# State-space layer, sparse attention and two feed-forward blocks for 256 tokens

A Trainium2 kernel in raw Bass, and a series of changes to it. Each change is traced through the code, then its result is given.

The kernel streams weights in units of up to eight 128-column blocks through a ring of four slots: the sync engine loads `raw`, the scalar engine rounds it into `w_hi`, the vector engine writes the remainder to `w_lo`, and the tensor engine multiplies both by the activations. Each output tile collects its main product in the first half of a PSUM bank and a correction in the second; `take_cross` copies the correction out and the vector engine adds the two. Semaphores `raw_landed`, `unit_rounded`, `unit_split`, `unit_used`, `cross_copied` and `tile_out` count units and tiles, and their thresholds order the ring and the banks. The phases are a state-space layer, a feed-forward block, attention over four key groups with a compressed branch, and a second feed-forward block, each starting from a normalised residual. Attention for each group but the last runs inside the loop that projects the next group's queries.

## The inputs

The reference program's inputs, by name, type and shape:

~~~text
x: float32 [1, 256, 2048]
mix_norm: float32 [2, 2048]
ffn_norm: float32 [2, 2048]
ssm_w_in: float32 [1, 2048, 10304]
ssm_conv_w: float32 [1, 4, 6144]
ssm_conv_b: float32 [1, 6144]
ssm_dt_bias: float32 [1, 64]
ssm_a_log: float32 [1, 64]
ssm_d: float32 [1, 64]
ssm_norm: float32 [1, 4096]
ssm_w_out: float32 [1, 4096, 2048]
nsa_w_in: float32 [1, 2048, 5168]
nsa_q_norm: float32 [1, 128]
nsa_k_norm: float32 [1, 128]
nsa_cmp_pos: float32 [1, 32, 128]
nsa_cmp_k_w1: float32 [1, 4096, 256]
nsa_cmp_k_w2: float32 [1, 256, 128]
nsa_cmp_v_w1: float32 [1, 4096, 256]
nsa_cmp_v_w2: float32 [1, 256, 128]
nsa_w_out: float32 [1, 2048, 2048]
gdn_w_in: float32 [0, 2048, 12352]
gdn_conv_w: float32 [0, 4, 8192]
gdn_a_log: float32 [0, 32]
gdn_dt_bias: float32 [0, 32]
gdn_norm: float32 [0, 128]
gdn_w_out: float32 [0, 4096, 2048]
sgu_w_in: float32 [0, 2048, 8192]
sgu_norm: float32 [0, 4096]
sgu_w_s: float32 [0, 16, 128, 128]
sgu_b_s: float32 [0, 16, 128]
sgu_w_out: float32 [0, 4096, 2048]
ffn_w_gu: float32 [2, 2048, 11264]
ffn_conv_w: float32 [2, 3, 5632]
ffn_conv_b: float32 [2, 5632]
ffn_w_down: float32 [2, 5632, 2048]
~~~

## The kernel

This version passes the check below. Parts that the changes do not touch are left out, as marked.

~~~python
from contextlib import ExitStack
import numpy as np
import concourse.bass as bass
from concourse import mybir
P = 128
T = 256
L = 128
D_TILES = 2048 // P
RING = 4
UNIT = 8
WARM = 16
EPS = 1e-6
GROUPS = 8
GH = 8
HD = 64
XT_G = 4
HEADS = GROUPS * GH
S_TILES = XT_G * GROUPS
FFN_TILES = 5632 // P
KVG = 4
HPG = 4
NCMP = T // 16 - 1
CMP_L = 32
CMP_N = 2 * KVG * NCMP
KVS_ORDER = [0, 1, 2, 3, 8, 9, 10, 11, 4, 5, 6, 7, 12, 13, 14, 15]
CMP_GAPS = [3, 4, 5, 5, 6, 7, 8, 8, 9, 10, 11, 11, 12, 13, 14, 14]
FOLD_BANK = [2, 6]
NEG = -1e30
FLOOR = -1e20
F32 = mybir.dt.float32
F32R = mybir.dt.float32r
ACT = mybir.ActivationFunctionType
ALU = mybir.AluOpType
AX = mybir.AxisListType
UNITS_OF = {16: [8, 8], 32: [8, 8, 8, 8], 44: [8, 7, 7, 8, 7, 7]}
CONST = {}
# ... lines 37 to 43 left out
N_CONST = _at
# ... lines 45 to 62 left out
    def plan(self, i):
        return self.first_order if isinstance(i, int) and i == 0 else self.order
    def ends(self, i):
        return {v: k for v, (k, c) in enumerate(self.plan(i)) if c == len(self.cuts) - 1}
# ... lines 67 to 80 left out
    def ends(self, i):
        return {v: k for v, (k, c) in enumerate(self.order) if k is not None and c == 1}
    def source(self, v):
        k, c = self.order[v]
        n = UNIT * P
        if k is None:
            part = slice(c % 8 * n // 2, (c % 8 + 1) * n // 2)
            return self.inner[c // 8 * 2:c // 8 * 2 + 2, :, part].rearrange("m p n -> p m n")
        return self.dram[self.tile_order[k], :, c * n:(c + 1) * n]
def trunk(nc, x_in, consts_in, head_in, w_ssm_in, w_ssm_out, w_gu0, w_gu1, w_down0, w_down1, w_nsa_in,
# ... lines 91 to 107 left out
    with ctx:
        def sb(name, shape, dt=F32, on=None):
            return (on or ctx).enter_context(nc.sbuf_tensor(name, shape, dt))
        def sem(name):
            return ctx.enter_context(nc.semaphore(name))
# ... lines 113 to 119 left out
        ident = sb("ident", [P, P])
        eps = sb("eps", [P, 2])
        cross = sb("cross", [P, 2, T])
        ssq = sb("ssq", [P, T])
        rstd = sb("rstd", [P, T])
        psq = sb("psq", [P, T])
        def col(name, i=0):
            a = CONST[name] + i
            return cst[:, a:a + 1]
        with ExitStack() as st:
            with ExitStack() as st2:
                xsq = [sb(f"xsq{c}", [P, 4, T], F32, st2) for c in range(4)]
                xg = [sb(f"xg{c}", [P, 4, T], F32, st2) for c in range(4)]
# ... lines 133 to 192 left out
        ps = [ctx.enter_context(nc.psum_tensor(f"ps{i}", [P, 2 * T], F32)) for i in range(8)]
        def bank(p, i, k):
            if p.first_banks and isinstance(i, int) and i == 0:
                return ps[p.first_banks[k]]
            return ps[p.banks[k % len(p.banks)]]
        cum_dram = nc.dram_tensor("cum_scratch", (HEADS, T), F32, kind="Internal").ap()
# ... lines 199 to 208 left out
        resid_step = sem("resid_step")
        xsq_ready, xg_ready = sem("xsq_ready"), sem("xg_ready")
        xy_ready = sem("xy_ready")
        sq_formed, ssq_step = sem("sq_formed"), sem("ssq_step")
        ssum_done, std_ready, rstd_ready = sem("ssum_done"), sem("std_ready"), sem("rstd_ready")
        xn_rounded, xn_ready = sem("xn_rounded"), sem("xn_ready")
        raw_sum = sem("raw_sum")
        out_stored = sem("out_stored")
        dt_abs, dt_exp, dt_step = sem("dt_abs"), sem("dt_exp"), sem("dt_step")
        a_exp, cum_ready, ncum_ready = sem("a_exp"), sem("cum_ready"), sem("ncum_ready")
        wend_ready, cum_stored, tk_formed, tk_ready = sem("wend_ready"), sem("cum_stored"), sem("tk_formed"), sem("tk_ready")
        pad_set, conv_begun, conv_tap, conv_act = sem("pad_set"), sem("conv_begun"), sem("conv_tap"), sem("conv_act")
        z_act = sem("z_act")
# ... lines 222 to 260 left out
        XN_READY = [4, 4 + D_TILES, 4 + 2 * D_TILES, 4 + 3 * D_TILES]
        def norm_weight(n, m):
            at = CONST["ffn_norm" if n % 2 else "mix_norm"] + n // 2 * D_TILES
            return cst[:, bass.ds(m + at, 1)]
        EARLY_UNITS, LATE_UNITS = [0, 1, 4, 7], [4, 5, 6, 7]
        def is_body(i, n):
            return isinstance(i, int) and i == n
        OPENING = [(0, 0), (1, 0), (0, 1), (1, 1)]
        def q_bodies(eng, body, attend):
            body(0)
            body(1)
            with eng.Fori(2, KVG) as g:
                body(g)
            for v in range(8):
                attend(KVG - 1, v)
        block = ctx.enter_context(nc.Block())
        @block.sync
        def _(sp):
            def load(p):
                def body(i):
                    for v in range(p.body):
                        w = p.unit0 + v + i * p.body
                        slot = (p.unit0 + v) % RING
                        if not isinstance(w, int) or w >= RING:
                            sp.wait_ge(unit_split, w - RING + 1)
                        if p is ph["kvs"]:
                            dst = raw[:, slot] if p.order[v][0] is not None else raw[:, slot].rearrange("p (m n) -> p m n", m=2)
                            sp.dma_start(dst, p.source(v)).then_inc(raw_landed[slot], 16)
                            continue
                        k, c = p.plan(i)[v]
                        if is_body(w, 1) or is_body(w, 2):
                            k, c = OPENING[w][0] - p.first, OPENING[w][1]
                        m = i * p.per_body + (k + p.first)
                        c0, n = sum(p.cuts[:c]), p.sizes[v]
                        sp.dma_start(raw[:, slot, 0:n * P], p.dram[m, :, c0 * P:(c0 + n) * P]).then_inc(raw_landed[slot], 16)
                loop(sp, 0, p.n, body)
            for c in range(4):
                sp.dma_start(resid[:, 4 * c:4 * c + 4], x_in[:, 4 * c:4 * c + 4]).then_inc(x_landed[c], 16)
# ... lines 299 to 304 left out
            loop(sp, 0, D_TILES, store)
            sp.wait_ge(out_stored, 16 * D_TILES)
        @block.scalar
        def _(act):
            act.dma_start(cst[:, 0:D_TILES], consts_in[:, 0:D_TILES]).then_inc(gains_landed, 16)
            act.wait_ge(eps_set, 1)
            act.activation(rstd[:, 0:2], eps[:], ACT.Sqrt)
            def round_unit(c, n, i=0, step=0):
                if not n:
                    return
                w, slot = c + i * step, c % RING
                act.wait_ge(raw_landed[slot], (c // RING + 1) * 16 + i * (step * 16 // RING))
                if c >= RING:
                    act.wait_ge(unit_used, w - RING + 1)
                act.activation(w_hi[:, slot, 0:n * P], raw[:, slot, 0:n * P], ACT.Copy).then_inc(unit_rounded, 1)
            def take_cross(p, i, k, n=T):
                t = p.tile0 + k + i * p.per_body
                end = 2 if p is ph["dt"] else next(v for v, ended in p.ends(i).items() if ended == k)
                act.wait_ge(unit_used, p.unit0 + end + 1 + i * p.body)
                if p.bank_age > 2 or p.first_banks:
                    act.wait_ge(tile_out, t - 1)
                act.activation(cross[:, (p.tile0 + k) % 2, 0:n], bank(p, i, k)[:, n:2 * n], ACT.Copy).then_inc(cross_copied, 1)
            def stream_std(n):
                act.wait_ge(ssum_done, n + 1)
                act.activation(rstd[:], ps[2][:, 0:T], ACT.Sqrt, scale=1.0 / (D_TILES * P), bias=eps[:, 0:1]).then_inc(std_ready, 1)
            for c in range(4):
                act.wait_ge(x_landed[c], 16)
                act.activation(xsq[c][:], resid[:, 4 * c:4 * c + 4], ACT.Square).then_inc(xsq_ready, 1)
            act.dma_start(cst[:, D_TILES:N_CONST], consts_in[:, D_TILES:N_CONST]).then_inc(consts_landed, 16)
            act.dma_start(hc[:], head_in).then_inc(consts_landed, 16)
            for w in range(2):
# ... lines 336 to 339 left out
            for k in range(4):
                act.wait_ge(xy_ready, k + 1)
                act.activation(xn[:, 4 * k:4 * k + 4, 0:T], xy[k][:], ACT.Copy).then_inc(xn_rounded, 1)
            act.wait_ge(consts_landed, 32)
            def dt_body(i, nxt):
                p = ph["dt"]
                round_unit(p.unit0 + RING, nxt[0])
                round_unit(p.unit0 + RING + 1, nxt[1])
                take_cross(p, 0, 0)
                act.activation(hc[:, 1:2], hc[:, 1:2], ACT.Exp).then_inc(a_exp, 1)
                act.wait_ge(tile_out, 1)
                act.activation(wcum[0:HEADS, 1], wcum[0:HEADS, 0], ACT.Abs).then_inc(dt_abs, 1)
                act.wait_ge(dt_abs, 1)
                act.activation(wcum[0:HEADS, 1], wcum[0:HEADS, 1], ACT.Exp, scale=-1.0).then_inc(dt_exp, 1)
# ... lines 354 to 378 left out
            DECAY_HEADS = (range(0, 2), range(2, 5), range(5, 8))
# ... lines 380 to 425 left out
            DECAY_ENDS = 5
            SCAN_ACT = ((1, scan_sbt), (3, scan_ecum), (3, lambda g: scan_decay(g, 0)), (4, lambda g: scan_decay(g, 1)),
# ... lines 428 to 442 left out
                def body(i, nxt):
                    for v in range(p.body):
                        if not (p is ph["nsa_out"] and is_body(i, 0) and v < RING):
                            round_unit(p.unit0 + RING + v, nxt[v], i, p.body)
                        if n < 4 and v == 0 and not is_body(i, 0):
                            weighted(n, i * p.per_body - 1, p)
                        if n < 4 and v - 1 in p.ends(i):
                            weighted(n, i * p.per_body + p.ends(i)[v - 1], p)
                        if v in p.ends(i):
                            take_cross(p, i, p.ends(i)[v])
                        if p is ph["ssm_out"] and is_body(i, 0):
                            last_scan_step(v)
# ... lines 455 to 458 left out
                def body(j, nxt):
                    jj = j + l * FFN_TILES
                    gate_at = 2 if is_body(j, 0) else 1
                    for v in range(4):
                        round_unit(p_gu.unit0 + RING + v, nxt[v], j, 4)
                        if v == gate_at and is_body(j, 0):
                            stream_std(1 + 2 * l)
                        if v == gate_at:
                            take_cross(p_gu, j, 0)
                        if v == gate_at + 1:
                            act.wait_ge(tile_out, p_gu.tile0 + 1 + 2 * j)
                            act.wait_ge(gate_act, jj)
                            act.activation(gcv[:], gpad[:, 2:2 + T], ACT.Identity,
                                           scale=cst[:, bass.ds(j * 3 + (CONST["ffn_conv_w"] + 3 * l * FFN_TILES + 2), 1)],
                                           bias=cst[:, bass.ds(j + (CONST["ffn_conv_b"] + l * FFN_TILES), 1)]).then_inc(gconv_begun, 1)
                        if v == 3:
                            act.wait_ge(gtap, jj * 2 + 2)
                            act.wait_ge(h_formed, jj)
                            act.activation(gact[:], gcv[:], ACT.Silu).then_inc(gate_act, 1)
                        if v == 3:
                            take_cross(p_gu, j, 1)
                            act.wait_ge(h_formed, jj + 1)
                            act.activation(hid[:, bass.ds(j, 1), 0:T], up[:].rearrange("p (o t) -> p o t", o=1), ACT.Copy).then_inc(hid_rounded, 1)
# ... lines 482 to 485 left out
            def plain_tiles(p, body_extra=None):
                def body(i, nxt):
                    for v in range(p.body):
                        round_unit(p.unit0 + RING + v, nxt[v], i, p.body)
                        if v == 2 and p is ph["kvc"] and is_body(i, 0):
                            stream_std(2)
                        if v in p.ends(i):
                            take_cross(p, i, p.ends(i)[v])
                bodies(act, p, body)
# ... lines 495 to 499 left out
            def cin_round(i):
                act.wait_ge(cin_formed, i + 1)
                act.activation(cin[i][:, 0:CMP_L * CMP_N].rearrange("p (l n) -> p l n", l=CMP_L)[:, :, 0:KVG * NCMP],
                               cin_f[i].rearrange("p l g n -> p l (g n)"), ACT.Copy).then_inc(cin_rounded, 1)
            def key_square(n):
                act.wait_ge(cin_ready, 2)
                act.wait_ge(tile_out, ph["kvs"].tile0 + 2 * n + 2)
                act.activation(ksq[n].rearrange("p (a t) -> p a t", a=2), keys[n], ACT.Square).then_inc(ksq_ready, 1)
            def key_std():
                act.wait_ge(kss_done, 1)
# ... lines 510 to 520 left out
                act.activation(kvt[:, g].rearrange("p a d -> p (a d)"), ps[2 + g][:], ACT.Copy).then_inc(vt_ready, 1)
            p = ph["kvs"]
            steps = {4: lambda: key_square(0), 5: lambda: key_square(1), 8: lambda: key_square(2), 9: lambda: key_square(3),
                     10: lambda: cmp_silu(0), 11: key_std}
            for v in range(p.body):
                round_unit(p.unit0 + RING + v, UNIT)
                if v in (4, 8):
                    cin_round(v // 4 - 1)
                if v in p.ends(0):
                    take_cross(p, 0, p.ends(0)[v])
                    if p.ends(0)[v] in steps:
                        steps[p.ends(0)[v]]()
                for i in range(2):
                    if v == p.inner_at[8 * i + 7]:
# ... lines 535 to 552 left out
            def attend(G, v):
                if v == 0:
                    act.wait_ge(qss_done, G + 1)
                    act.wait_ge(exp_done, HPG * G)
                    act.activation(rq[:], ps[6][:, 0:2 * HPG].rearrange("p (c h) -> p c h", c=2), ACT.Sqrt,
                                   bias=eps[:, 1:2]).then_inc(qstd_ready, 1)
                if 3 <= v <= 6:
                    pt0_copy(G, v - 3)
                if 1 <= v <= 4:
                    exps(G, v - 1)
                if v >= 5:
                    o_round(G, v - 5)
                if v == 7:
                    o_round(G, 3)
# ... lines 567 to 591 left out
                    round_unit(ph["nsa_out"].unit0 + RING + LATE_UNITS.index(v), UNIT)
            q_bodies(act, q_body, last_attend)
            out_tiles(ph["nsa_out"], 3)
            ffn(1, ph["gu1"], ph["down1"])
        @block.tensor
        def _(pe):
            def gemm_unit(p, i, v, x, n=T):
                k, cut = p.plan(i)[v]
                k0, slot = sum(p.cuts[:cut]), (p.unit0 + v) % RING
                t = p.tile0 + k
                acc = bank(p, i, k)
                before = p.bank_age
                if p.first_banks and is_body(i, 1):
                    pe.wait_ge(tile_out, p.tile0)
                elif cut == 0 and not (p.first_banks and is_body(i, 0)) and (not isinstance(i, int) or t + i * p.per_body >= before):
                    pe.wait_ge(tile_out, t - before + 1 + i * p.per_body)
                pe.wait_ge(unit_split, p.unit0 + v + 1 + i * p.body)
                blocks(acc, x, range(k0, k0 + p.sizes[v]), slot, p.blocks, n)
            def blocks(acc, x, kbs, slot, n_blocks, n=T, quarters=False):
                for b, kb in enumerate(kbs):
                    cols = slice(b * P, (b + 1) * P)
                    if quarters and kb % 4 == 0:
                        pe.wait_ge(xn_ready, kb // 4 + 1)
                    pe.matmul(acc[:, n:2 * n], w_lo[:, slot, cols], x[:, kb, 0:n], start=(kb == 0), stop=False, skip_group_check=True)
                    mm = pe.matmul(acc[:, 0:2 * n], w_hi[:, slot, cols], x[:, kb, 0:2 * n], start=False, stop=(kb == n_blocks - 1),
                                   skip_group_check=True)
                mm.then_inc(unit_used, 1)
            def cmp_unit(p, v, u):
                i, slot = u // 8, (p.unit0 + v) % RING
                if u % 8 == 0:
                    pe.wait_ge(cin_ready, i + 1)
                    pe.wait_ge(cmp_copied, i)
                pe.wait_ge(unit_split, p.unit0 + v + 1)
                acc = ps[7][0:CMP_N, 0:T].rearrange("p (m n) -> p m n", m=2)
                for b in range(4):
                    l = u % 8 * 4 + b
                    rows = cin[i][:, l * CMP_N:(l + 1) * CMP_N]
                    hi, lo = (w[:, slot].rearrange("p (m n) -> p m n", m=2)[:, :, b * P:(b + 1) * P] for w in (w_hi, w_lo))
                    pe.matmul(acc, rows, hi, start=(l == 0), stop=False)
                    mm = pe.matmul(acc, rows, lo, start=False, stop=(l == CMP_L - 1))
                mm.then_inc(unit_used, 1)
            def cmp_fold(i):
                pe.wait_ge(fold_set, 1)
# ... lines 635 to 637 left out
                for f in range(2):
                    mm = pe.matmul(ps[FOLD_BANK[i]][:, f * KVG * NCMP:(f + 1) * KVG * NCMP], halves[i][:, f * P:(f + 1) * P],
                                   fold[0:CMP_N], start=True, stop=True)
                mm.then_inc(cmp_folded, 1)
            def stream_norm(n):
                pe.wait_ge(ssq_step, D_TILES * n)
                pe.matmul(ps[2][:, 0:T], ones[:], ssq[:], start=True, stop=True).then_inc(ssum_done, 1)
            def gemm_first(n, p):
                second = [c for k, c in p.plan(0)].index(1)
                for v in range(p.body):
                    if v == 0:
                        pe.wait_ge(xn_ready, XN_READY[n] - D_TILES // 2)
                    if v == second:
                        pe.wait_ge(xn_ready, XN_READY[n])
                    gemm_unit(p, 0, v, xn)
                    if v == second:
                        stream_norm(n)
            def gemm(p, x, first=0, n=T):
                def body(i):
                    for v in range(p.body):
                        gemm_unit(p, i, v, x, n)
                loop(pe, first, p.n, body)
# ... lines 660 to 662 left out
            for c in range(4):
                pe.wait_ge(xsq_ready, c + 1)
                for m in range(4):
                    mm = pe.matmul(ps[2][:, 0:T], ones[:], xsq[c][:, m], start=(c + m == 0), stop=(c + m == 6))
            mm.then_inc(ssum_done, 1)
            for m in range(2 * WARM):
                pe.matmul(ps[3][:, 0:P], ones[:], ones[:], start=True, stop=True)
            for w, (m, c) in enumerate(OPENING):
                p = ph["ssm" if m else "dt"]
                pe.wait_ge(unit_split, w + 1)
                blocks(bank(p, 0, 0), xn, range(8 * c, 8 * c + 8), w, p.blocks, quarters=(m == 0))
            pe.wait_ge(ident_set, 1)
            def turn_dt():
                pe.wait_ge(ncum_ready, 1)
                pe.wait_ge(wend_ready, 1)
                for a, src in enumerate((wcum[0:HEADS, 4, 0], wcum[0:HEADS, 4, 1], wcum[0:HEADS, 6, 0], wcum[0:HEADS, 6, 1],
                                         wcum[0:HEADS, 7, 0])):
                    mm = pe.transpose(ps[3][:, a * HEADS:(a + 1) * HEADS], src, ident[0:HEADS, 0:HEADS])
                mm.then_inc(tk_formed, 1)
            def scan_turn(g):
                pe.wait_ge(conv_act, 6 * g + 6)
# ... lines 684 to 693 left out
            def scan_state(g):
                pe.wait_ge(xw_ready, g + 1)
                pe.wait_ge(sbt_ready, g + 1)
                pe.matmul(ps[4][:], sbt[:, 2 * L:3 * L], xw[:], start=True, stop=True).then_inc(state_done, 1)
            def scan_y(g):
                pe.wait_ge(w_ready, g + 1)
                pe.wait_ge(state_ready, g + 1)
                pe.wait_ge(cex_ready, g + 1)
                for h in range(GH):
# ... lines 703 to 706 left out
                    mm = pe.matmul(y[:, L:T], xw[:, xh], cex[:, h], start=False, stop=True)
                mm.then_inc(y_done, 1)
            def scan_sumsq(g):
                pe.wait_ge(sq_summed, g + 1)
                pe.matmul(ps[4][:, 0:T], ones[:], xdt[:, 0, 0:T], start=True, stop=True).then_inc(gss_done, 1)
            p = ph["ssm"]
            SCAN_PE = ((0, scan_turn), (4, scan_state), (9, scan_y), (14, scan_sumsq))
            def ssm_body(g, scan=True):
                for v in range(0 if scan else 2, p.body):
                    gemm_unit(p, g, v, xn)
                    if scan:
                        for at, stage in SCAN_PE:
                            if at == v:
                                stage(g - 1)
                    elif v == 12:
                        turn_dt()
            ssm_body(0, scan=False)
            loop(pe, 1, p.n, ssm_body)
            p = ph["ssm_out"]
            for v in range(p.body):
                if v == 6:
# ... lines 728 to 734 left out
            gemm(p, y_ssm, first=1)
            def spacer(at, x):
                pe.matmul(ps[at][:, 0:T], ones[:], x, start=True, stop=True)
            def ffn(l, p_gu, p_down):
                gemm_first(1 + 2 * l, p_gu)
                for j in (1, 2):
                    for v in range(p_gu.body):
                        gemm_unit(p_gu, j, v, xn)
                spacer(3, ssq[:])
                gemm(p_gu, xn, first=3)
                for v in range(p_down.body):
                    k, c = p_down.plan(0)[v]
                    if k == 0:
                        pe.wait_ge(hid_ready, l * FFN_TILES + sum(p_down.cuts[:c + 1]))
                    gemm_unit(p_down, 0, v, hid)
                gemm(p_down, hid, first=1)
# ... lines 751 to 754 left out
            def key_sums():
                pe.wait_ge(ksq_ready, 4)
                for a in range(4 * KVG):
                    mm = pe.matmul(ps[6][:, a:a + 1], ksq[a // 4][:, (a % 4) * L:(a % 4 + 1) * L], ones[:, 0:1], start=True, stop=True)
                mm.then_inc(kss_done, 1)
            def key_scales():
                pe.wait_ge(kdiag_ready, 2)
                pe.wait_ge(chid_ready, 1)
                for n in range(4):
                    pe.matmul(ps[2 + n][:], ones[:], kdiag[:, 4 * n:4 * n + 4], start=True, stop=True).then_inc(kbc_done, 1)
            def turn_values(g):
                pe.wait_ge(tile_out, ph["kvs"].tile0 + 12 + g + 1)
                pe.wait_ge(k_ready, g + 1)
                for a in range(4):
                    tile = (12, 20)[a // 2] + g
                    mm = pe.transpose(ps[2 + g][:, a * P:(a + 1) * P], kv[:, tile, (a % 2) * L:(a % 2 + 1) * L], ident[:])
                mm.then_inc(vt_done, 1)
            p = ph["kvs"]
            steps = {9: lambda: cmp_fold(0), 10: key_sums, 13: key_scales}
# ... lines 774 to 782 left out
            def compressed():
                pe.wait_ge(w2_landed, 16)
                pe.wait_ge(chid_ready, 2)
                for m in range(2):
                    mm = pe.matmul(ps[6][:, 0:KVG * NCMP], w2[:, m], chid[:, m], start=(m == 0), stop=(m == 1))
                mm.then_inc(kcmp_done, 1)
                for g in range(KVG):
                    for m in range(2):
                        mm = pe.matmul(ps[7][0:NCMP, g * P:(g + 1) * P], chid[:, 2 + m, g * NCMP:(g + 1) * NCMP], w2[:, 2 + m],
                                       start=(m == 0), stop=(m == 1))
                mm.then_inc(vcmp_done, 1)
            def turn_gates():
                pe.wait_ge(gexp_ready, 1)
                pe.wait_ge(vcmp_out, 1)
                for c in range(2):
                    mm = pe.transpose(ps[7][:, c * 48:(c + 1) * 48], gate[0:48, c * L:(c + 1) * L], ident[0:48, 0:48])
                mm.then_inc(gt_done, 1)
            kvf, kcf = kv[:].rearrange("p a t -> p (a t)"), kc[:].rearrange("p g n -> p (g n)")
            def query_sums(G):
                pe.wait_ge(qsq_ready, HPG * (G + 1))
                pe.wait_ge(pt0_ready, HPG * G)
                for h in range(HPG):
                    for c in range(2):
                        a = c * HPG + h
                        mm = pe.matmul(ps[6][:, a:a + 1], qsq[:, h, c * L:(c + 1) * L], ones[:, 0:1], start=True, stop=True)
                mm.then_inc(qss_done, 1)
            def scores(G, h):
                pe.wait_ge(masked, G * HPG + h)
# ... lines 811 to 815 left out
                mm = pe.matmul(ps[3][:, L:3 * L], q_st[:, h, L:T], kvf[:, bass.ds((G + 16) * T, T)], start=True, stop=True)
                mm.then_inc(scores_done, 1)
            def turn_probs(G, h):
                u = h % 3
# ... lines 820 to 839 left out
            def attend(G, v):
                if 3 <= v <= 6:
                    turn_probs(G, v - 3)
                if v < 4:
                    scores(G, v)
                if v == 0:
                    query_sums(G)
                if v >= 4:
                    outputs(G, v - 4)
            def q_body(g):
                if is_body(g, 1):
                    pe.wait_ge(k_ready, 5)
                for v in range(ph["q"].body):
# ... lines 853 to 861 left out
                    elif v == 3:
                        pe.wait_ge(ksq_ready, 5)
                        pe.matmul(ps[6][:, P:P + KVG * NCMP], ones[:], kcsq, start=True, stop=True).then_inc(kss_done, 1)
                    elif v == 5:
                        turn_gates()
            def last_attend(G, v):
# ... lines 868 to 870 left out
                if v == EARLY_UNITS[2]:
                    pe.wait_ge(masked, D_TILES)
                if v in EARLY_UNITS:
                    gemm_unit(ph["nsa_out"], 0, EARLY_UNITS.index(v), o_nsa)
            q_bodies(pe, q_body, last_attend)
            pe.wait_ge(o_ready, D_TILES)
            for v in range(RING, ph["nsa_out"].body):
                gemm_unit(ph["nsa_out"], 0, v, o_nsa)
            spacer(4, kv[:, 16])
            gemm(ph["nsa_out"], o_nsa, first=1)
            ffn(1, ph["gu1"], ph["down1"])
        @block.vector
        def _(dve):
            TT, TS, STT = dve.tensor_tensor, dve.tensor_scalar, dve.scalar_tensor_tensor
            def split_unit(c, n, i=0, step=0):
                if not n:
                    return
                w, slot = c + i * step, c % RING
                dve.wait_ge(unit_rounded, w + 1)
                TT(w_lo[:, slot, 0:n * P], raw[:, slot, 0:n * P], w_hi[:, slot, 0:n * P].bitcast(F32), ALU.subtract).then_inc(unit_split, 1)
            def tile_sum(p, i, k, dst, n=T):
                dve.wait_ge(cross_copied, p.tile0 + k + 1 + i * p.per_body)
                summed = TT(dst, bank(p, i, k)[:, 0:n], cross[:, (p.tile0 + k) % 2, 0:n], ALU.add)
                if p.tile0 in SCALED:
                    summed.then_inc(raw_sum, 1)
                    dve.wait_ge(raw_sum, SCALED[p.tile0] + k + 1 + i * p.per_body)
                    TT(dst, dst, rstd[:] if len(dst.shape) == 2 else rstd[:].unsqueeze(1), ALU.mult).then_inc(tile_out, 1)
                else:
                    summed.then_inc(tile_out, 1)
# ... lines 900 to 906 left out
            def scaled(k):
                TT(xy[k][:], xg[k][:], rstd[:].unsqueeze(1).broadcast_to([P, 4, T]), ALU.mult).then_inc(xy_ready, 1)
            def rest(k):
                dve.wait_ge(xn_rounded, k + 1)
                TT(xn[:, 4 * k:4 * k + 4, T:2 * T], xy[k][:], xn[:, 4 * k:4 * k + 4, 0:T].bitcast(F32), ALU.subtract).then_inc(xn_ready, 1)
            dve.wait_ge(gains_landed, 16)
            for c in range(4):
# ... lines 914 to 920 left out
            dve.wait_ge(xg_ready, 4)
            for k in (0, 2):
                scaled(k)
                scaled(k + 1)
                rest(k)
                rest(k + 1)
                split_unit(2 + k // 2, unit_sizes[2 + k // 2])
            dve.wait_ge(consts_landed, 32)
            def dt_body(i, nxt):
                p = ph["dt"]
                split_unit(p.unit0 + RING, nxt[0])
                split_unit(p.unit0 + RING + 1, nxt[1])
                dve.wait_ge(cross_copied, 1)
                STT(h[0], ps[0][0:HEADS, 0:T], hc[:, 0:1], cross[0:HEADS, 0], ALU.add, ALU.add).then_inc(tile_out, 1)
                dve.wait_ge(tile_out, 1)
                TS(h[4], h[0], 0.0, None, ALU.max)
# ... lines 937 to 1011 left out
            SCAN_DVE = ((1, scan_xdt), (5, scan_w), (10, scan_yz), (15, scan_norm), (17, scan_rest))
            p = ph["ssm"]
            def ssm_body(g, nxt, scan=True):
                for v in range(p.body):
                    k = v // 2
                    taps = v % 2 == 0 and 1 <= k <= 6
                    split_unit(p.unit0 + RING + v, nxt[v], g, p.body)
                    if taps:
                        conv_tap_of(g, k - 1, 2)
                        conv_tap_of(g, k - 1, 1)
                    if v % 2 and k < 6:
                        conv_pad(p, g, k)
                    if scan:
                        for at, stage in SCAN_DVE:
                            if at == v:
                                stage(g - 1)
                    if taps:
                        conv_tap_of(g, k - 1, 0)
                    if not scan:
                        dt_part(v)
                    if v % 2 and k >= 6:
                        if k == 6 and scan:
                            dve.wait_ge(yz_step, 2 * g)
                        tile_sum(p, g, k, sz[:, k - 6])
# ... lines 1036 to 1050 left out
                def body(i, nxt):
                    for v in range(p.body):
                        if not (p is ph["nsa_out"] and is_body(i, 0) and v < RING):
                            split_unit(p.unit0 + RING + v, nxt[v], i, p.body)
                        if n < 4 and v == 0 and not is_body(i, 0):
                            weighted_rest(n, i * p.per_body - 1)
                        if n < 4 and v - 1 in p.ends(i):
                            weighted_rest(n, i * p.per_body + p.ends(i)[v - 1])
                        if p is ph["ssm_out"] and is_body(i, 0):
                            last_scan_step(v)
                        if v in p.ends(i):
                            k = p.ends(i)[v]
                            t = (p.tile0 + k) % 2
                            m = i * p.per_body + k
                            row = resid[:, bass.ds(m, 1)].rearrange("p o t -> p (o t)")
                            dve.wait_ge(cross_copied, p.tile0 + k + 1 + i * p.per_body)
                            TT(row, row, cross[:, t], ALU.add).then_inc(resid_step, 1)
                            dve.wait_ge(resid_step, RESID[p.tile0] + k + 1 + i * p.per_body)
                            TT(row, bank(p, i, k)[:, 0:T], row, ALU.add).then_inc(tile_out, 1)
# ... lines 1070 to 1072 left out
            RESID = {ph[a].tile0: D_TILES * n for n, a in enumerate(("ssm_out", "down0", "nsa_out", "down1"))}
# ... lines 1074 to 1107 left out
                def body(i, nxt):
                    for v in range(p.body):
                        split_unit(p.unit0 + RING + v, nxt[v], i, p.body)
                        if v == 2 and p is ph["kvc"] and is_body(i, 0):
                            stream_rstd(2)
                        if v in p.ends(i):
                            tile_sum(p, i, p.ends(i)[v], dst(i * p.per_body + p.ends(i)[v]))
                bodies(dve, p, body)
            plain_tiles(ph["kvc"], lambda m: kv[:, bass.ds(m, 1)].rearrange("p o t -> p (o t)"))
            plain_tiles(ph["gates"], lambda m: gate[:])
            TT(kqn[:], col("k_norm"), col("q_norm"), ALU.mult).then_inc(kqn_ready, 1)
            def cin_form(i, g):
                dve.wait_ge(tile_out, ph["kvc"].tile0 + 8)
                for half in range(2):
                    a = CONST["pos"] + 16 * half
                    last = TT(cin_f[i][:, 16 * half:16 * half + 16, g],
                              kv[:, 4 * i + g].rearrange("p (n l) -> p l n", l=16)[:, :, half:half + NCMP],
                              cst[:, a:a + 16].unsqueeze(2).broadcast_to([P, 16, NCMP]), ALU.add)
                if g == KVG - 1:
                    last.then_inc(cin_formed, 1)
            def cin_rest(i):
                n = KVG * NCMP
                both = cin[i][:, 0:CMP_L * CMP_N].rearrange("p (l n) -> p l n", l=CMP_L)
                dve.wait_ge(cin_rounded, i + 1)
                TT(both[:, :, n:2 * n], cin_f[i].rearrange("p l g n -> p l (g n)"), both[:, :, 0:n].bitcast(F32), ALU.subtract).then_inc(cin_ready, 1)
            def norm_keys(n):
                dve.wait_ge(kqn_ready, 1)
                dve.wait_ge(kbc_done, n + 1)
                STT(keys[n], keys[n], kqn[:], ps[2 + n][:].rearrange("p (a t) -> p a t", a=2), ALU.mult, ALU.mult).then_inc(k_ready, 1)
            def key_roots():
                dve.wait_ge(kstd_ready, 1)
                dve.reciprocal(krs[:], krs[:]).then_inc(krs_ready, 1)
                dve.wait_ge(krs_ready, 1)
            def key_diagonals(half):
                a = slice(2 * KVG * half, 2 * KVG * (half + 1))
                TT(kdiag[:, a], ident[:].unsqueeze(1).broadcast_to([P, 2 * KVG, L]), krs[:, a].unsqueeze(2).broadcast_to([P, 2 * KVG, L]),
                   ALU.mult).then_inc(kdiag_ready, 1)
            p = ph["kvs"]
            for v in range(p.body):
# ... lines 1147 to 1162 left out
            def mask(G, h):
                u = h % 3
                dve.wait_ge(scores_done, G * HPG + (h + 1))
                dve.wait_ge(turned_p, G * HPG + h // 3)
                TT(prc[:, u, :, 0:NCMP], ps[2][:, 0:2 * (NCMP + L)].rearrange("p (c n) -> p c n", c=2)[:, :, 0:NCMP], mskc[:], ALU.add).then_inc(cmp_masked, 1)
                for b in range(2):
                    for c, cut in enumerate((slice(0, L), slice(L, 3 * L))):
                        at = cut.start + (0 if b else (c + 1) * NCMP)
                        last = dve.tensor_tensor_reduce(prs[u][:, b, cut], ps[2 + b][:, at:at + (c + 1) * L], msk[:, cut], 1.0, NEG,
                                                        ALU.add, ALU.max, mx[:, h, 2 * b + 2 + c:2 * b + 3 + c])
                last.then_inc(masked, 1)
                dve.wait_ge(cmp_masked, G * HPG + (h + 1))
                dve.tensor_reduce(mx[:, h, 0:2], prc[:, u], AX.X, ALU.max).then_inc(cmp_max, 1)
                dve.wait_ge(cmp_max, G * HPG + (h + 1))
                dve.wait_ge(masked, G * HPG + (h + 1))
                if h == 0:
                    dve.wait_ge(qstd_ready, G + 1)
                    dve.reciprocal(rq[:], rq[:]).then_inc(rq_step, 1)
                dve.wait_ge(rq_step, G + 1)
                STT(nm[:, h].rearrange("p (b c) -> p b c", b=3), mx[:, h].rearrange("p (b c) -> p b c", b=3), -1.0,
                    rq[:, :, h:h + 1].rearrange("p c o -> p o c").broadcast_to([P, 3, 2]), ALU.mult, ALU.mult).then_inc(nm_ready, 1)
            def normalise(G, h):
                u = h % 3
                H = G * HPG + h
                dve.wait_ge(exp_done, H + 1)
                TS(den[:, h], den[:, h], 1e-30, None, ALU.max).then_inc(den_step, 1)
                dve.wait_ge(den_step, H * 2 + 1)
                dve.reciprocal(den[:, h], den[:, h]).then_inc(den_step, 1)
                dve.wait_ge(den_step, H * 2 + 2)
                TT(cf[:, h].rearrange("p (b c) -> p b c", b=3), den[:, h].rearrange("p (b c) -> p b c", b=3),
# ... lines 1193 to 1200 left out
                last.then_inc(probs_ready, 1)
            def pt1_copy(G, h):
                dve.wait_ge(turned_p, G * HPG + (h + 1))
                dve.tensor_copy(pts[h % 2][:, 1, 0:3 * L], ps[7][:, 0:3 * L])
                dve.tensor_copy(pts[h % 2][0:NCMP, 1, 3 * L:4 * L], ps[7][0:NCMP, 3 * L:4 * L]).then_inc(pt1_ready, 1)
            def o_rest(G, h):
                dve.wait_ge(o_rounded, G * HPG + (h + 1))
                row = o_nsa[:, bass.ds(G * HPG + h, 1)].rearrange("p o t -> p (o t)")
                TT(row[:, T:2 * T], ps[4 + h % 2][:, 0:T], row[:, 0:T].bitcast(F32), ALU.subtract).then_inc(o_ready, 1)
            def attend(G, v):
                if 3 <= v <= 6:
                    pt1_copy(G, v - 3)
                if v < 4:
                    mask(G, v)
                if 1 <= v <= 4:
                    normalise(G, v - 1)
                if v >= 5:
                    o_rest(G, v - 5)
                if v == 7:
                    o_rest(G, 3)
            def q_body(g):
                p = ph["q"]
                for v in range(p.body):
                    split_unit(p.unit0 + RING + v, UNIT, g, p.body)
                    if v % 2:
                        if is_body(g, 0):
                            dve.wait_ge(kbc_done, 4)
                        else:
                            dve.wait_ge(scores_done, (g - 1) * HPG + (v // 2 + 1))
                        tile_sum(p, g, v // 2, q_st[:, v // 2])
# ... lines 1231 to 1235 left out
                    elif v == 5:
                        dve.wait_ge(kstd_ready, 2)
                        dve.reciprocal(krc[:], krc[:]).then_inc(krs_ready, 1)
                        dve.wait_ge(krs_ready, 2)
                        by_group = [a.rearrange("p (g n) -> p g n", g=KVG) for a in (ps[6][:, 0:KVG * NCMP], krc[:])]
                        STT(kc[:, :, 0:NCMP], by_group[0], kqn[:], by_group[1], ALU.mult, ALU.mult).then_inc(k_ready, 1)
                    elif v == 6:
                        dve.wait_ge(gt_done, 1)
                        TS(gate_t[:].rearrange("p c h -> p (c h)"), ps[7][:, 0:96], 1.0, None, ALU.add).then_inc(gsig_step, 1)
                        dve.wait_ge(gsig_step, 1)
                        dve.reciprocal(gate_t[:], gate_t[:]).then_inc(gt_ready, 1)
                        dve.wait_ge(mask_ready, 1)
                        dve.wait_ge(gt_ready, 1)
                        dve.memset(prc[:], FLOOR).then_inc(floor_set, 1)
                        dve.wait_ge(floor_set, 1)
            def last_attend(G, v):
                attend(G, v)
                if v in LATE_UNITS:
                    split_unit(ph["nsa_out"].unit0 + RING + LATE_UNITS.index(v), UNIT)
            q_bodies(dve, q_body, last_attend)
            out_tiles(ph["nsa_out"], 3)
            ffn(1, ph["gu1"], ph["down1"])
        @block.gpsimd
        def _(pool):
# ... lines 1260 to 1264 left out
            def stream_squares(n, p):
                def ready(m):
                    pool.wait_ge(tile_out, p.tile0 + 1 + m)
                def add(m):
                    ready(m)
                    row = resid[:, bass.ds(m, 1)].rearrange("p o t -> p (o t)")
                    pool.wait_ge(ssq_step, D_TILES * (n - 1) + m)
                    pool.tensor_tensor(psq[:], row, row, ALU.mult).then_inc(sq_formed, 1)
                    pool.wait_ge(sq_formed, (D_TILES - 1) * (n - 1) + m)
                    pool.tensor_tensor(ssq[:], ssq[:], psq[:], ALU.add).then_inc(ssq_step, 1)
                ready(0)
# ... lines 1276 to 1352 left out
def kernel(**inputs):
# ... lines 1354 to 1397 left out
    args = {k: nc.dram_tensor(k, v.shape, mybir.dt.from_np(v.dtype), kind="ExternalInput").ap() for k, v in arrays.items()}
    out = nc.dram_tensor("out", (P, D_TILES, T), F32, kind="ExternalOutput").ap()
# ... lines 1400 to 1404 left out
~~~

## The check

Each version is built for the chip and then run in the instruction-level simulator with its race detector on. The run must end, and the outputs must be finite and agree with the reference within bounds. A version can fail by a data race (a PSUM bank conflict among them), a semaphore race, a deadlock, NaN or inf, wrong values, a read of memory that it has not written, or a refusal by the build. The simulator fills memory that was never written with NaN and refuses most reads of bytes that still belong to an earlier tile.

## Change 1, to the kernel above

~~~diff
--- before.py
+++ after.py
@@ -712,7 +712,7 @@
             p = ph["ssm"]
             SCAN_PE = ((0, scan_turn), (4, scan_state), (9, scan_y), (14, scan_sumsq))
             def ssm_body(g, scan=True):
-                for v in range(0 if scan else 2, p.body):
+                for v in range(p.body):
                     gemm_unit(p, g, v, xn)
                     if scan:
                         for at, stage in SCAN_PE:
@@ -758,7 +758,7 @@
                     mm = pe.matmul(ps[6][:, a:a + 1], ksq[a // 4][:, (a % 4) * L:(a % 4 + 1) * L], ones[:, 0:1], start=True, stop=True)
                 mm.then_inc(kss_done, 1)
             def key_scales():
-                pe.wait_ge(kdiag_ready, 2)
+                pe.wait_ge(kdiag_ready, 1)
                 pe.wait_ge(chid_ready, 1)
                 for n in range(4):
                     pe.matmul(ps[2 + n][:], ones[:], kdiag[:, 4 * n:4 * n + 4], start=True, stop=True).then_inc(kbc_done, 1)
@@ -792,7 +792,7 @@
                                        start=(m == 0), stop=(m == 1))
                 mm.then_inc(vcmp_done, 1)
             def turn_gates():
-                pe.wait_ge(gexp_ready, 1)
+                pe.wait_ge(gsig_step, 2)
                 pe.wait_ge(vcmp_out, 1)
                 for c in range(2):
                     mm = pe.transpose(ps[7][:, c * 48:(c + 1) * 48], gate[0:48, c * L:(c + 1) * L], ident[0:48, 0:48])
~~~

The change makes `ssm_body(0, scan=False)` run every unit from 0, lowers the `kdiag_ready` wait in `key_scales` to 1, and makes `turn_gates` wait for `gsig_step` 2 in place of `gexp_ready`. Two things are to be checked: whether each `ssm` unit is multiplied and counted in `unit_used` exactly once, and whether `gsig_step` reaches 2 without needing the `gt_done` that `turn_gates` raises.

`OPENING` already multiplies units w = 0 to 3. Its entries (1, 0) and (1, 1) are both units of the first `ssm` tile, and each `blocks` call raises `unit_used` once. `dt` owns units 0 and 1, so `ssm` begins at unit 2. With `range(p.body)`, `gemm_unit(p, 0, 0, xn)` reads slot 2 a second time, behind a wait for `unit_split` 3 that is already met. The next writer of that slot is `round_unit` for w = 6, which waits for `unit_used` at `w - RING + 1` = 3. The third unit of `OPENING` supplies that count, so nothing keeps the scalar engine from overwriting `w_hi` slot 2 under the repeated read. That is a data race.

The one printed increment of `gsig_step` is the add on `gate_t`, behind `dve.wait_ge(gt_done, 1)`. `turn_gates` wants 2 before it raises `gt_done`, which is a circle. `key_scales` also reads `kdiag` columns 8 to 15 with one half counted. Both faults lie in the attention phases; the race in the first `ssm` body is met first.

Verdict: it fails with a data race.

Result: the version failed with a data race.

~~~text
RaceCondition: Single-core race (core 0)
WRITE(w_hi) without proper synchronization with prior op READ(w_hi) which is PE instruction #130, but this WRITE is only synchronized with PE instructions through #112.
Prior Instruction I-4276 :  PE Matmult out=[dt.float32@ps1_set:[[512, 128], [1, 512]]] in=[dt.float32r@xn_set:[[8192, 128], [1, 512]], dt.float32r@w_hi_set+2048:[[4096, 128], [1, 128]]] start_tensor_calc=False stop_tensor_calc=False tile_size=(128, 128) tile_position=(0, 0) 
Current Instruction I-1254 : ACT Activation wait:S[unit_used]>=3 out=[dt.float32r@w_hi_set+2048:[[4096, 128], [1, 1024]]] in=[dt.float32@raw_set+2048:[[4096, 128], [1, 1024]], 0, 1, 0] func=ActivationFunctionType.Copy  update:S[unit_rounded]++1
~~~

## Change 2, to the kernel above

~~~diff
--- before.py
+++ after.py
@@ -265,7 +265,6 @@
         EARLY_UNITS, LATE_UNITS = [0, 1, 4, 7], [4, 5, 6, 7]
         def is_body(i, n):
             return isinstance(i, int) and i == n
-        OPENING = [(0, 0), (1, 0), (0, 1), (1, 1)]
         def q_bodies(eng, body, attend):
             body(0)
             body(1)
@@ -288,8 +287,6 @@
                             sp.dma_start(dst, p.source(v)).then_inc(raw_landed[slot], 16)
                             continue
                         k, c = p.plan(i)[v]
-                        if is_body(w, 1) or is_body(w, 2):
-                            k, c = OPENING[w][0] - p.first, OPENING[w][1]
                         m = i * p.per_body + (k + p.first)
                         c0, n = sum(p.cuts[:c]), p.sizes[v]
                         sp.dma_start(raw[:, slot, 0:n * P], p.dram[m, :, c0 * P:(c0 + n) * P]).then_inc(raw_landed[slot], 16)
@@ -319,7 +316,7 @@
                 act.activation(w_hi[:, slot, 0:n * P], raw[:, slot, 0:n * P], ACT.Copy).then_inc(unit_rounded, 1)
             def take_cross(p, i, k, n=T):
                 t = p.tile0 + k + i * p.per_body
-                end = 2 if p is ph["dt"] else next(v for v, ended in p.ends(i).items() if ended == k)
+                end = next(v for v, ended in p.ends(i).items() if ended == k)
                 act.wait_ge(unit_used, p.unit0 + end + 1 + i * p.body)
                 if p.bank_age > 2 or p.first_banks:
                     act.wait_ge(tile_out, t - 1)
@@ -595,7 +592,7 @@
             ffn(1, ph["gu1"], ph["down1"])
         @block.tensor
         def _(pe):
-            def gemm_unit(p, i, v, x, n=T):
+            def gemm_unit(p, i, v, x, n=T, quarters=False):
                 k, cut = p.plan(i)[v]
                 k0, slot = sum(p.cuts[:cut]), (p.unit0 + v) % RING
                 t = p.tile0 + k
@@ -605,15 +602,13 @@
                     pe.wait_ge(tile_out, p.tile0)
                 elif cut == 0 and not (p.first_banks and is_body(i, 0)) and (not isinstance(i, int) or t + i * p.per_body >= before):
                     pe.wait_ge(tile_out, t - before + 1 + i * p.per_body)
+                slots = [(k0 + b, slice(b * P, (b + 1) * P)) for b in range(p.sizes[v])]
                 pe.wait_ge(unit_split, p.unit0 + v + 1 + i * p.body)
-                blocks(acc, x, range(k0, k0 + p.sizes[v]), slot, p.blocks, n)
-            def blocks(acc, x, kbs, slot, n_blocks, n=T, quarters=False):
-                for b, kb in enumerate(kbs):
-                    cols = slice(b * P, (b + 1) * P)
+                for kb, cols in slots:
                     if quarters and kb % 4 == 0:
                         pe.wait_ge(xn_ready, kb // 4 + 1)
                     pe.matmul(acc[:, n:2 * n], w_lo[:, slot, cols], x[:, kb, 0:n], start=(kb == 0), stop=False, skip_group_check=True)
-                    mm = pe.matmul(acc[:, 0:2 * n], w_hi[:, slot, cols], x[:, kb, 0:2 * n], start=False, stop=(kb == n_blocks - 1),
+                    mm = pe.matmul(acc[:, 0:2 * n], w_hi[:, slot, cols], x[:, kb, 0:2 * n], start=False, stop=(kb == p.blocks - 1),
                                    skip_group_check=True)
                 mm.then_inc(unit_used, 1)
             def cmp_unit(p, v, u):
@@ -667,10 +662,8 @@
             mm.then_inc(ssum_done, 1)
             for m in range(2 * WARM):
                 pe.matmul(ps[3][:, 0:P], ones[:], ones[:], start=True, stop=True)
-            for w, (m, c) in enumerate(OPENING):
-                p = ph["ssm" if m else "dt"]
-                pe.wait_ge(unit_split, w + 1)
-                blocks(bank(p, 0, 0), xn, range(8 * c, 8 * c + 8), w, p.blocks, quarters=(m == 0))
+            for v in range(ph["dt"].body):
+                gemm_unit(ph["dt"], 0, v, xn, quarters=True)
             pe.wait_ge(ident_set, 1)
             def turn_dt():
                 pe.wait_ge(ncum_ready, 1)
@@ -712,7 +705,7 @@
             p = ph["ssm"]
             SCAN_PE = ((0, scan_turn), (4, scan_state), (9, scan_y), (14, scan_sumsq))
             def ssm_body(g, scan=True):
-                for v in range(0 if scan else 2, p.body):
+                for v in range(p.body):
                     gemm_unit(p, g, v, xn)
                     if scan:
                         for at, stage in SCAN_PE:
@@ -876,7 +869,7 @@
             pe.wait_ge(o_ready, D_TILES)
             for v in range(RING, ph["nsa_out"].body):
                 gemm_unit(ph["nsa_out"], 0, v, o_nsa)
-            spacer(4, kv[:, 16])
+            spacer(4, kv[:, 8])
             gemm(ph["nsa_out"], o_nsa, first=1)
             ffn(1, ph["gu1"], ph["down1"])
         @block.vector
@@ -924,7 +917,8 @@
                 scaled(k + 1)
                 rest(k)
                 rest(k + 1)
-                split_unit(2 + k // 2, unit_sizes[2 + k // 2])
+            for w in range(2, RING):
+                split_unit(w, unit_sizes[w])
             dve.wait_ge(consts_landed, 32)
             def dt_body(i, nxt):
                 p = ph["dt"]
@@ -1116,6 +1110,10 @@
             plain_tiles(ph["kvc"], lambda m: kv[:, bass.ds(m, 1)].rearrange("p o t -> p (o t)"))
             plain_tiles(ph["gates"], lambda m: gate[:])
             TT(kqn[:], col("k_norm"), col("q_norm"), ALU.mult).then_inc(kqn_ready, 1)
+            dve.wait_ge(gexp_ready, 1)
+            TS(gate[:], gate[:], 1.0, None, ALU.add).then_inc(gsig_step, 1)
+            dve.wait_ge(gsig_step, 1)
+            dve.reciprocal(gate[:], gate[:]).then_inc(gsig_step, 1)
             def cin_form(i, g):
                 dve.wait_ge(tile_out, ph["kvc"].tile0 + 8)
                 for half in range(2):
@@ -1133,7 +1131,7 @@
             def norm_keys(n):
                 dve.wait_ge(kqn_ready, 1)
                 dve.wait_ge(kbc_done, n + 1)
-                STT(keys[n], keys[n], kqn[:], ps[2 + n][:].rearrange("p (a t) -> p a t", a=2), ALU.mult, ALU.mult).then_inc(k_ready, 1)
+                STT(keys[n], keys[n], kqn[:], ps[2 + n][:], ALU.mult, ALU.mult).then_inc(k_ready, 1)
             def key_roots():
                 dve.wait_ge(kstd_ready, 1)
                 dve.reciprocal(krs[:], krs[:]).then_inc(krs_ready, 1)
~~~

The change runs `dt`'s units before `ssm`'s without `OPENING`, adds an in-place add and reciprocal on `gate`, drops a rearrange in `norm_keys`, and changes a `spacer` operand. Two things are to be checked: whether `gate_t` receives the sigmoid once, from a `gate` ordered before `turn_gates`, and whether `keys[n]` and the plain `ps[2 + n]` operand have shapes that `STT` accepts together.

The new lines after `kqn_ready` raise `gsig_step` to 1 with the add on `gate` and to 2 with its reciprocal. Later, at `elif v == 6:` in `q_body`, the add into `gate_t` raises it to 3, and `dve.wait_ge(gsig_step, 1)` stands before `dve.reciprocal(gate_t[:], gate_t[:])`. That threshold was passed two increments earlier, so the wait no longer stands for the add just issued. The Trainium skill's VectorE page says the drain between Vector operations does not make a read after a write safe; a semaphore, or another Vector operation in between, does. The reciprocal therefore reads `gate_t` unordered against its writer, a data race.

The values are wrong too: add and reciprocal act on `gate`, then again on `gate_t`. Only the comparison of outputs would show that, after the race.

`key_square` pairs `keys[n]` with a view of 2 by `T`, 512 elements per partition. `ps[2 + n]` has `2 * T` = 512, and the dropped rearrange only named them as 2 by 256. The same elements meet in the same order.

Verdict: it fails with a data race.

Result: the version failed with a data race.

~~~text
RaceCondition: Single-core race (core 0)
READ(gate_t) without proper synchronization with prior op WRITE(gate_t) which is DVE instruction #1498, but this READ is only synchronized with DVE instructions through #1495.
Prior Instruction I-12689 : DVE TensorScalarPtr wait:S[gt_done]>=1 out=[dt.float32@gate_t_set:[[96, 128], [1, 96]]] in=[dt.float32@ps7_set:[[512, 128], [1, 96]], 1] op0=AluOpType.add reverse0=False op1=AluOpType.bypass reverse1=False apply_transpose=False is_tensor_scalar_addr=False is_scalar_tensor_tensor=False is_tensor_tensor_scan=False negate_second_output=False  update:S[gsig_step]++1
Current Instruction I-12691 : DVE Reciprocal wait:S[gsig_step]>=1 out=[dt.float32@gate_t_set:[[96, 128], [1, 96]]] in=[dt.float32@gate_t_set:[[96, 128], [1, 96]]]  update:S[gt_ready]++1
  F
~~~

## Change 3, to the kernel above

~~~diff
--- before.py
+++ after.py
@@ -8,7 +8,7 @@
 D_TILES = 2048 // P
 RING = 4
 UNIT = 8
-WARM = 16
+WARM = 12
 EPS = 1e-6
 GROUPS = 8
 GH = 8
@@ -123,6 +123,7 @@
         ssq = sb("ssq", [P, T])
         rstd = sb("rstd", [P, T])
         psq = sb("psq", [P, T])
+        both = cross[0:HD].rearrange("p c t -> p (c t)")
         def col(name, i=0):
             a = CONST[name] + i
             return cst[:, a:a + 1]
@@ -212,7 +213,7 @@
         sq_formed, ssq_step = sem("sq_formed"), sem("ssq_step")
         ssum_done, std_ready, rstd_ready = sem("ssum_done"), sem("std_ready"), sem("rstd_ready")
         xn_rounded, xn_ready = sem("xn_rounded"), sem("xn_ready")
-        raw_sum = sem("raw_sum")
+        raw_sum, halves_joined = sem("raw_sum"), sem("halves_joined")
         out_stored = sem("out_stored")
         dt_abs, dt_exp, dt_step = sem("dt_abs"), sem("dt_exp"), sem("dt_step")
         a_exp, cum_ready, ncum_ready = sem("a_exp"), sem("cum_ready"), sem("ncum_ready")
@@ -718,7 +719,7 @@
                         for at, stage in SCAN_PE:
                             if at == v:
                                 stage(g - 1)
-                    elif v == 12:
+                    elif v == 13:
                         turn_dt()
             ssm_body(0, scan=False)
             loop(pe, 1, p.n, ssm_body)
@@ -1173,6 +1174,7 @@
                 last.then_inc(masked, 1)
                 dve.wait_ge(cmp_masked, G * HPG + (h + 1))
                 dve.tensor_reduce(mx[:, h, 0:2], prc[:, u], AX.X, ALU.max).then_inc(cmp_max, 1)
+            def shift(G, h):
                 dve.wait_ge(cmp_max, G * HPG + (h + 1))
                 dve.wait_ge(masked, G * HPG + (h + 1))
                 if h == 0:
@@ -1207,11 +1209,18 @@
                 dve.wait_ge(o_rounded, G * HPG + (h + 1))
                 row = o_nsa[:, bass.ds(G * HPG + h, 1)].rearrange("p o t -> p (o t)")
                 TT(row[:, T:2 * T], ps[4 + h % 2][:, 0:T], row[:, 0:T].bitcast(F32), ALU.subtract).then_inc(o_ready, 1)
-            def attend(G, v):
-                if 3 <= v <= 6:
-                    pt1_copy(G, v - 3)
+            def attend_first(G, v):
+                if v == 3:
+                    pt1_copy(G, 0)
                 if v < 4:
                     mask(G, v)
+                if 1 <= v <= 3:
+                    shift(G, v)
+            def attend(G, v):
+                if v == 0:
+                    shift(G, 0)
+                if 4 <= v <= 6:
+                    pt1_copy(G, v - 3)
                 if 1 <= v <= 4:
                     normalise(G, v - 1)
                 if v >= 5:
@@ -1221,6 +1230,8 @@
             def q_body(g):
                 p = ph["q"]
                 for v in range(p.body):
+                    if not is_body(g, 0):
+                        attend_first(g - 1, v)
                     split_unit(p.unit0 + RING + v, UNIT, g, p.body)
                     if v % 2:
                         if is_body(g, 0):
@@ -1249,6 +1260,7 @@
                         dve.memset(prc[:], FLOOR).then_inc(floor_set, 1)
                         dve.wait_ge(floor_set, 1)
             def last_attend(G, v):
+                attend_first(G, v)
                 attend(G, v)
                 if v in LATE_UNITS:
                     split_unit(ph["nsa_out"].unit0 + RING + LATE_UNITS.index(v), UNIT)
~~~

The change splits `mask` into `mask` and `shift`, runs `attend_first` ahead of `split_unit` and `tile_sum`, moves `turn_dt` to unit 13, shortens the warm-up, and adds two unused names. Two things are to be checked: whether every wait in `attend_first` is met by work independent of the steps now behind it, and whether `shift` reads `rq` only after `shift(G, 0)` has inverted it.

`mask(G, v)` waits for `scores_done` 4G + v + 1 and `turned_p` 4G + v // 3. On the tensor engine, the `gemm_unit` of step v needs a unit split `RING` = 4 steps before, and a tile's first unit needs a `tile_out` from an earlier step's `tile_sum`. `scores(G, v)` waits for `masked` 4G + v, raised by the preceding mask. At v = 3, `turned_p` 4G + 1, which `pt1_copy(G, 0)` also wants, comes from `turn_probs(G, 0)` on probabilities that `normalise(G, 0)` made at step 1. No wait in `attend_first` needs the split or sum behind it.

`shift(G, 0)` sits in `attend` at v = 0: it waits for `qstd_ready`, inverts `rq` and raises `rq_step` to G + 1. `shift(G, 1)` to `shift(G, 3)` come at steps 1 to 3 and wait for that same G + 1, so they read the inverted `rq`.

In `last_attend` the two calls are adjacent, which restores the old sequence. `turn_dt` keeps its two waits one unit later, and `tk_formed` still follows its last transpose.

Verdict: it passes the check.

Result: the version passed the check.

## Change 4, to the kernel above

~~~diff
--- before.py
+++ after.py
@@ -265,7 +265,6 @@
         EARLY_UNITS, LATE_UNITS = [0, 1, 4, 7], [4, 5, 6, 7]
         def is_body(i, n):
             return isinstance(i, int) and i == n
-        OPENING = [(0, 0), (1, 0), (0, 1), (1, 1)]
         def q_bodies(eng, body, attend):
             body(0)
             body(1)
@@ -288,8 +287,6 @@
                             sp.dma_start(dst, p.source(v)).then_inc(raw_landed[slot], 16)
                             continue
                         k, c = p.plan(i)[v]
-                        if is_body(w, 1) or is_body(w, 2):
-                            k, c = OPENING[w][0] - p.first, OPENING[w][1]
                         m = i * p.per_body + (k + p.first)
                         c0, n = sum(p.cuts[:c]), p.sizes[v]
                         sp.dma_start(raw[:, slot, 0:n * P], p.dram[m, :, c0 * P:(c0 + n) * P]).then_inc(raw_landed[slot], 16)
@@ -319,7 +316,7 @@
                 act.activation(w_hi[:, slot, 0:n * P], raw[:, slot, 0:n * P], ACT.Copy).then_inc(unit_rounded, 1)
             def take_cross(p, i, k, n=T):
                 t = p.tile0 + k + i * p.per_body
-                end = 2 if p is ph["dt"] else next(v for v, ended in p.ends(i).items() if ended == k)
+                end = next(v for v, ended in p.ends(i).items() if ended == k)
                 act.wait_ge(unit_used, p.unit0 + end + 1 + i * p.body)
                 if p.bank_age > 2 or p.first_banks:
                     act.wait_ge(tile_out, t - 1)
@@ -595,7 +592,7 @@
             ffn(1, ph["gu1"], ph["down1"])
         @block.tensor
         def _(pe):
-            def gemm_unit(p, i, v, x, n=T):
+            def gemm_unit(p, i, v, x, n=T, quarters=False):
                 k, cut = p.plan(i)[v]
                 k0, slot = sum(p.cuts[:cut]), (p.unit0 + v) % RING
                 t = p.tile0 + k
@@ -605,15 +602,13 @@
                     pe.wait_ge(tile_out, p.tile0)
                 elif cut == 0 and not (p.first_banks and is_body(i, 0)) and (not isinstance(i, int) or t + i * p.per_body >= before):
                     pe.wait_ge(tile_out, t - before + 1 + i * p.per_body)
+                slots = [(k0 + b, slice(b * P, (b + 1) * P)) for b in range(p.sizes[v])]
                 pe.wait_ge(unit_split, p.unit0 + v + 1 + i * p.body)
-                blocks(acc, x, range(k0, k0 + p.sizes[v]), slot, p.blocks, n)
-            def blocks(acc, x, kbs, slot, n_blocks, n=T, quarters=False):
-                for b, kb in enumerate(kbs):
-                    cols = slice(b * P, (b + 1) * P)
+                for kb, cols in slots:
                     if quarters and kb % 4 == 0:
                         pe.wait_ge(xn_ready, kb // 4 + 1)
                     pe.matmul(acc[:, n:2 * n], w_lo[:, slot, cols], x[:, kb, 0:n], start=(kb == 0), stop=False, skip_group_check=True)
-                    mm = pe.matmul(acc[:, 0:2 * n], w_hi[:, slot, cols], x[:, kb, 0:2 * n], start=False, stop=(kb == n_blocks - 1),
+                    mm = pe.matmul(acc[:, 0:2 * n], w_hi[:, slot, cols], x[:, kb, 0:2 * n], start=False, stop=(kb == p.blocks - 1),
                                    skip_group_check=True)
                 mm.then_inc(unit_used, 1)
             def cmp_unit(p, v, u):
@@ -646,11 +641,11 @@
                 second = [c for k, c in p.plan(0)].index(1)
                 for v in range(p.body):
                     if v == 0:
-                        pe.wait_ge(xn_ready, XN_READY[n] - D_TILES // 2)
+                        pe.wait_ge(xn_ready, 2 if n == 0 else XN_READY[n] - D_TILES // 2)
                     if v == second:
                         pe.wait_ge(xn_ready, XN_READY[n])
                     gemm_unit(p, 0, v, xn)
-                    if v == second:
+                    if v == second and n:
                         stream_norm(n)
             def gemm(p, x, first=0, n=T):
                 def body(i):
@@ -667,10 +662,7 @@
             mm.then_inc(ssum_done, 1)
             for m in range(2 * WARM):
                 pe.matmul(ps[3][:, 0:P], ones[:], ones[:], start=True, stop=True)
-            for w, (m, c) in enumerate(OPENING):
-                p = ph["ssm" if m else "dt"]
-                pe.wait_ge(unit_split, w + 1)
-                blocks(bank(p, 0, 0), xn, range(8 * c, 8 * c + 8), w, p.blocks, quarters=(m == 0))
+            gemm_first(0, ph["dt"])
             pe.wait_ge(ident_set, 1)
             def turn_dt():
                 pe.wait_ge(ncum_ready, 1)
@@ -712,7 +704,7 @@
             p = ph["ssm"]
             SCAN_PE = ((0, scan_turn), (4, scan_state), (9, scan_y), (14, scan_sumsq))
             def ssm_body(g, scan=True):
-                for v in range(0 if scan else 2, p.body):
+                for v in range(p.body):
                     gemm_unit(p, g, v, xn)
                     if scan:
                         for at, stage in SCAN_PE:
@@ -924,7 +916,8 @@
                 scaled(k + 1)
                 rest(k)
                 rest(k + 1)
-                split_unit(2 + k // 2, unit_sizes[2 + k // 2])
+            for w in range(2, RING):
+                split_unit(w, unit_sizes[w])
             dve.wait_ge(consts_landed, 32)
             def dt_body(i, nxt):
                 p = ph["dt"]
~~~

The change drops `OPENING`, runs `dt`'s units first through `gemm_first(0, ph["dt"])` with its own `xn_ready` threshold and no `stream_norm`, and starts `ssm_body` at unit 0. Two things are to be checked: whether the waits for `xn_ready` 2 and 4 cover every `xn` block each `dt` unit reads, and whether loads, `take_cross` and matmuls agree on the new unit order.

`rest(k)` writes the second half of `xn` blocks 4k to 4k + 3, after waiting `xn_rounded` k + 1 for the first half, and raises `xn_ready` once, for k = 0 to 3 in order. A count of 2 thus means blocks 0 to 7 are whole, and 4 means all 16. `UNITS_OF[16]` is `[8, 8]`: unit 0 of `dt` reads blocks 0 to 7 behind 2, and unit 1, where `second` is 1, reads 8 to 15 behind `XN_READY[0]` = 4. Every read is covered. With n = 0 no `stream_norm` runs, so `ssum_done` keeps the single increment of the `xsq` sums.

Loader and `gemm_unit` both take the cut from `p.plan(i)[v]` and the slot from `(p.unit0 + v) % RING`: `dt` in slots 0 and 1, the first `ssm` tile in 2 and 3. `take_cross` for `dt` finds its end at v = 1 and waits for `unit_used` 2, exactly both units. Starting `ssm_body` at 0 counts each unit once, so `w - RING + 1` names the slot's last user. Splits 2 and 3 wait only for `unit_rounded`.

Verdict: it passes the check.

Result: the version passed the check.
